# A change to a kernel

A Trainium2 kernel in raw Bass. Each change is traced through the code before it is run; then its result is given, and at the end why.

## The inputs

From the reference program:

~~~python
D_MODEL = 1024
BATCH = 1
SEQ = 256
DEPTH = 1
D_POOL = D_MODEL
POOL_GROUPS = 4
POOL_GROUP_DIM = D_POOL // POOL_GROUPS
POOL_WINDOWS = (2, 4, 8, 16)
D_MLSTM = D_MODEL
MLSTM_HEADS = 4
HEAD_DIM = D_MLSTM // MLSTM_HEADS
N_DIRS = 2
CONV_WIDTH = 5
CHUNK = 128
N_BRANCHES = 2
EPS = 1e-6
NEG_INIT = -1e30
SPLIT_SIZES = (D_POOL, D_POOL, D_MLSTM, D_MLSTM, D_MLSTM, D_MLSTM, D_MLSTM,
               2 * N_DIRS * MLSTM_HEADS, D_MODEL, D_MODEL)
D_IN = 2 * D_POOL + 5 * D_MLSTM + 2 * N_DIRS * MLSTM_HEADS + N_BRANCHES * D_MODEL
DEPTH_2 = 2
NORM_EPS = 1e-6
ROPE_THETA = 10000.0
Q_BLOCK = 128
A_HEADS = 8
A_HEAD_DIM = 64
IDX_HEADS = 8
IDX_DIM = 64
DSA_TOPK_MAX = 256
B_HEADS = 8
B_HEAD_DIM = 64
MOBA_BLOCK = 256
MOBA_TOPK = 3
MOBA_Q_CHUNK = 16
EVEN_IN_COLS = int(sum(EVEN_COLS))
EVEN_SPLITS = tuple(int(c) for c in np.cumsum(EVEN_COLS)[:-1])
EVEN_OUT_COLS = A_HEADS * A_HEAD_DIM + B_HEADS * B_HEAD_DIM
C_HEADS = 16
C_NOPE = 64
C_ROPE = 32
C_V = 64
def setup_inputs(seed=0):
    out = dict(first_inputs(seed))
    for name, value in second_inputs(seed + 1).items():
        if name != "x":
            out[name + "_2"] = value
    return out
def setup_inputs(seed=0):
    import zlib
    import numpy as np
    out = dict(_drawn_inputs(seed))
    spreads = {}
    factors = {'conv_qk_b': 6.537,
     'b_igate': 8.0,
     'attn_norm_2': 3.763,
     'ffn_norm_2': 8.0,
     'final_norm_2': 2.863,
     'mla_q_norm_2': 8.0,
     'mla_kv_norm_2': 8.0,
     'peer_w_q_2': 3.795,
     'peer_sub_keys_2': 3.802,
     'peer_u_2': 4.185,
     'peer_v_2': 3.783}
    for name, (base, spread) in spreads.items():
        noise = np.random.default_rng([zlib.crc32(name.encode()), seed]).standard_normal(out[name].shape)
        drawn = base * np.exp(spread * noise) if base else spread * noise
        out[name] = __import__('jax').numpy.asarray(drawn.astype(out[name].dtype))
    for name, factor in factors.items():
        out[name] = (out[name] * factor).astype(out[name].dtype)
    return out
~~~

## The kernel

This version passes the check below. Parts that the changes do not touch are left out, as marked.

~~~python
from contextlib import ExitStack
import numpy as np
import concourse.bass as bass
from concourse import mybir
F32 = mybir.dt.float32
F32R = mybir.dt.float32r
F16 = mybir.dt.float16
B16 = mybir.dt.bfloat16
I32 = mybir.dt.int32
U32 = mybir.dt.uint32
ALU = mybir.AluOpType
ACT = mybir.ActivationFunctionType
AX = mybir.AxisListType
P = 128
S = 256
# ... lines 16 to 35 left out
TOPK = S // 4
# ... lines 37 to 45 left out
PH, NKEYS, PK = 8, 128, 16
TILE = MLA_COLS
SLOTS = 4
# ... lines 49 to 58 left out
for _name, _width in (("ident", P), ("causal", SC), ("freq64", 32), ("freq32", 16), ("iota", NKEYS)):
# ... lines 60 to 66 left out
TILES = ([("w_proj_pool", j, D) for j in range(KT)]
# ... lines 68 to 72 left out
         + [("peer_u0", j, D) for j in range(NKEYS)] + [("peer_v0", j, D) for j in range(NKEYS)]
# ... lines 74 to 79 left out
         + [("peer_u1", j, D) for j in range(NKEYS)] + [("peer_v1", j, D) for j in range(NKEYS)])
# ... lines 81 to 160 left out
def const(g, name, rows=P):
    a = CST[name]
    width = {"ident": P, "causal": SC, "freq64": 32, "freq32": 16, "iota": NKEYS}[name]
# ... lines 164 to 240 left out
def first_layer(nc, g, ins):
    sb = g["sb"] = g["carver"]()
    sem, bank, x, wbuf = g["sem"], g["bank"], g["x"], g["wbuf"]
    with ExitStack() as own:
# ... lines 245 to 300 left out
        n_hi_done, n_lo_done, in_hi_done, in_lo_done, piece_done, bank_free, low_kept = (
            sem(n) for n in ("n_hi_done", "n_lo_done", "in_hi_done", "in_lo_done", "piece_done", "bank_free", "low_kept"))
# ... lines 303 to 318 left out
        with nc.Block() as block:
# ... lines 320 to 337 left out
            def _(pe):
# ... lines 339 to 353 left out
                with pe.Fori(0, NSEC) as i:
                    for j in range(PIECES):
                        b, e, slot = j // 4, j // 2 % 2, j % SLOTS_IN
                        pe.wait_ge(in_lo_done, PIECES * i + j + 1)
                        if j % 4 == 0:
                            pe.wait_ge(bank_free, 4 * i + b + 1)
# ... lines 360 to 378 left out
            def _(act):
                act.sem_inc(bank_free, 2)
# ... lines 381 to 429 left out
                for j in range(PIECES):
# ... lines 431 to 434 left out
                    elif j % 8 == 2:
                        part = section("o")[:, j // 2 - 1:j // 2 + 3, :]
                        act.wait_ge(bank_free, 2 + 4 * (SEC["o"] + 1))
# ... lines 438 to 451 left out
                act.wait_ge(bank_free, 2 + 4 * NSEC)
# ... lines 453 to 475 left out
            def _(dve):
# ... lines 477 to 499 left out
                def add_parts(i, b):
                    part = proj[:, bass.ds(i * KT + 2 * b, 2), :]
                    dve.wait_ge(low_kept, 4 * i + b + 1)
                    nc.vector.tensor_tensor(part, bank[:, 2 * (b % 2):2 * (b % 2) + 2, S:2 * S], part, ALU.add).then_inc(bank_free, 1)
# ... lines 504 to 563 left out
                dve.wait_ge(bank_free, 2 + 4 * 2)
# ... lines 565 to 591 left out
                dve.wait_ge(bank_free, 2 + 4 * (SEC["z_b"] + 1))
# ... lines 593 to 648 left out
def mlstm_layer(nc, g, ins, b):
# ... lines 650 to 660 left out
    logs, decay, weighted = (
# ... lines 662 to 684 left out
    def tensor(pe):
# ... lines 686 to 717 left out
        def numerators(u):
# ... lines 719 to 724 left out
            for t in range(NT):
                seen = range(t, NT) if back else range(t + 1)
                for st in seen:
                    last = nc.tensor.matmul(bank[:, 2 * (u % 2) + t, 0:HD + 1], weighted[u % 2][:, st, t * P:(t + 1) * P],
# ... lines 729 to 758 left out
    def vector(dve):
# ... lines 760 to 787 left out
        def weigh(u):
# ... lines 789 to 792 left out
            nc.vector.scalar_tensor_tensor(out=weighted[u % 2].rearrange("p s t -> p (s t)"), in0=bank[:, 4, :],
# ... lines 794 to 1123 left out
def even_layer(nc, g, ins):
# ... lines 1125 to 1152 left out
    ROUNDS = TOPK // 8
# ... lines 1154 to 1289 left out
    def vector(dve):
# ... lines 1291 to 1337 left out
        def between(n):
# ... lines 1339 to 1341 left out
            rounds = ((0,), (1,), (2,), (3,), (4, 5), (6, 7))[n] if n <= last else ()
            for r in rounds:
                select_round(r)
            if n == last:
                dve.wait_ge(select, 1 + 4 * ROUNDS)
# ... lines 1347 to 1599 left out
def expert_layer(nc, g, ins, i):
# ... lines 1601 to 1606 left out
    M_NEXT = M_V + NKEYS
    HALVES = 2 * PH
    PICKS = PH * PK
    STEP = 2 * SLOTS
    ROUNDS = NKEYS // STEP
    HALF = NKEYS // 2
    GROUP = 8
    WEIGHT_ONE = 4096.0
    NGROUP = S // GROUP
    TURN_BANKS = (0, 1, 4, 5)
    hidden_at = sb.at()
    hidden = sb(f"{tag}_hidden", [P, NKEYS, S])
    picks_T = sb(f"{tag}_picks_T", [P, 4, S], F16)
    PAIRS = GROUP // 2
    wide = sb(f"{tag}_wide", [P, NKEYS, 2], F16)
    is_first = [sb(f"{tag}_is_first{b}", [P, PAIRS, HALF, 2], F16) for b in range(2)]
    hot_first = [sb(f"{tag}_hot_first{b}", [P, 2, PAIRS, HALF, 2], F16) for b in range(2)]
    hot_second = [sb(f"{tag}_hot_second{b}", [P, PAIRS, NKEYS, 2], F16) for b in range(2)]
# ... lines 1625 to 1627 left out
    keys = flat(16, 24).rearrange("p (j n) -> p j n", n=NKEYS)
# ... lines 1629 to 1636 left out
    lo_done, hi_done, used = g["lo_done"], g["hi_done"], g["used"]
# ... lines 1638 to 1643 left out
    bank_free = sem(f"{tag}_bank_free")
    half_step, best_step, pick_step, soft_step, exps_done, picks_turned, picks_kept = (
        sem(f"{tag}_{n}") for n in ("half_step", "best_step", "pick_step", "soft_step", "exps_done", "picks_turned", "picks_kept"))
    first_done, hots_done, weights_done, weighted = (
        [sem(f"{tag}_{n}{h}") for h in range(2)] for n in ("first_done", "hots_done", "weights_done", "weighted"))
# ... lines 1649 to 1664 left out
    def load_table(sp, table, base):
        with sp.Fori(0, ROUNDS) as r:
            for j in range(STEP):
                sp.wait_ge(lo_done, STEP * r + base + j - SLOTS + 1)
                sp.dma_start(ring[:, (base + j) % SLOTS, 0:D], table[bass.ds(STEP * r + j, 1), :, :].rearrange("a p c -> p (a c)")).then_inc(
                    g["ring_loaded"][(base + j) % SLOTS], DMA)
    def sync(sp):
        for j in range(STEP):
# ... lines 1673 to 1676 left out
        for j in range(STEP, HALVES):
# ... lines 1678 to 1683 left out
    def one_hots(dve, half, n, b, first_done, done):
# ... lines 1685 to 1689 left out
        nc.vector.tensor_tensor(hot_second[b][:, :, :, :], wide[:, :, :].unsqueeze(1).to_broadcast([P, PAIRS, NKEYS, 2]),
                                pairs(1, NKEYS), ALU.is_equal).then_inc(done, 1)
# ... lines 1692 to 1695 left out
    def weights(pe, n, b, hots_done, weighted, done):
        pe.wait_ge(hots_done, 2 * (n + 1))
        pe.wait_ge(weighted, n + 1)
# ... lines 1699 to 1704 left out
    def weigh(dve, half, n, b, weights_done, weighted):
        dve.wait_ge(weights_done, n + 1)
        part = hidden[:, half * HALF:(half + 1) * HALF, bass.ds(GROUP * n, GROUP)]
        nc.vector.scalar_tensor_tensor(out=part, in0=bank[:, 2 + b, 0:GROUP * HALF].rearrange("p (m a) -> p a m", m=GROUP),
                                       scalar=1.0 / WEIGHT_ONE, in1=part, op0=ALU.mult, op1=ALU.mult).then_inc(weighted, 1)
    MANY, ROUNDS_MANY, WEIGHING = 6, 2, 7
    def groups_behind(q, j, many):
        first = MANY * q if many else MANY * ROUNDS_MANY + STEP // 2 * (q - ROUNDS_MANY)
        at_ = ([0], [1], [], [2], [3], [], [4], [5])[j] if many else ([0], [], [1], [], [2], [], [3], [])[j]
        return [(first + n, n % 2) for n in at_]
    FIRST_WEIGHING = ROUNDS - WEIGHING
    at = 0
    def piece(n, dt=F32):
        nonlocal at
        at += n
        return scratch[:, at - n:at].bitcast(dt) if dt is not F32 else scratch[:, at - n:at]
    half_best = [piece(HALVES * PK).rearrange("p (j k) -> p j k", k=PK) for t in range(NT)]
    half_index = [piece(HALVES * PK, U32).rearrange("p (j k) -> p j k", k=PK) for t in range(NT)]
    half_key = [piece(HALVES * PK).rearrange("p (j k) -> p j k", k=PK) for t in range(NT)]
    best = [piece(PICKS).rearrange("p (h k) -> p h k", k=PK) for t in range(NT)]
    below = [piece(PICKS).rearrange("p (h k) -> p h k", k=PK) for t in range(NT)]
    place = [piece(PICKS, U32).rearrange("p (h k) -> p h k", k=PK) for t in range(NT)]
    nibble = piece(PICKS, U32).rearrange("p (h k) -> p h k", k=PK)
    chosen = piece(PICKS).rearrange("p (h k) -> p h k", k=PK)
    pick = piece(NT * 3 * PICKS).rearrange("p (t j c) -> p t j c", t=NT, j=3)
    total = piece(NT * PH).rearrange("p (t h) -> p t h", t=NT)
    def tensor(pe):
        def turn_x(k):
            if k % 4 == 0:
                x_ready(pe, k // 4)
            turn_columns(nc, g, pe, lambda t, k: x[:, t, k * P:(k + 1) * P], k, TURN_BANKS[k % 4], ns["turned"])
        for k in range(4):
            turn_x(k)
        def seed(t):
            for c in range(2):
                nc.tensor.matmul(sums(t, c), ident, x[:, t, c * CHUNK:(c + 1) * CHUNK], start=True, stop=False, skip_group_check=True)
        def turn_normed(first):
            for k in range(first, first + 4):
                turn_columns(nc, g, pe, lambda t, k: xn[:, t, k * P:(k + 1) * P], k, TURN_BANKS[k % 4], xn_turned)
        def parts_ready(k):
            pe.wait_ge(ns["part_lo"], k + 1)
            if k < 4:
                turn_x(k + 4)
        x_ready(pe, 1)
        seed(1)
        for j in range(HALVES):
            if j >= 4 and j % 2 == 0:
                pe.wait_ge(q_kept, j // 2 - 1)
            columns_product(nc, pe, g, M_Q + j, bank[:, 2 + j // 2 % 2, (j % 2) * S:(j % 2 + 1) * S], q_hi, q_lo,
                            None if j else parts_ready)
            if j == 6:
                pe.wait_ge(xn_done, NT)
                turn_normed(0)
            if j == 9:
                pe.wait_ge(h_lo_done, 4)
                turn_normed(4)
        pe.wait_ge(h_lo_done, KT)
        seed(0)
        pe.wait_ge(q_kept, HALVES // 2)
        pe.wait_ge(keys_loaded, DMA)
        pe.wait_ge(h_lo_done, KT)
        for t in range(NT):
            for j in range(HALVES):
                if t and j % 4 == 0:
                    pe.wait_ge(sc_kept[j // 4 % 2], j // 8 + 1)
                last = nc.tensor.matmul(bank[:, j // 4, (j % 4) * P:(j % 4 + 1) * P], q_T[:, j, t * P:(t + 1) * P],
                                        keys[:, j, :], start=True, stop=True)
                if j % 4 == 3:
                    last.then_inc(sc_done, 1)
        pe.sem_inc(weighted[0], 2)
        for n in range(2):
            pe.wait_ge(sc_kept[n], 4)
        def experts(r, j):
            a, b, slot = STEP * r + j, j // 2 % 2, (M_U + j) % SLOTS
            pe.wait_ge(lo_done, a + M_U + 1)
            if j % 2 == 0:
                pe.wait_ge(bank_free, STEP // 2 * r + j // 2 + 1)
            for k in range(KT):
                last = three_products(nc, bank[:, b, (j % 2) * S:(j % 2 + 1) * S], tile_hi[:, slot, :], tile_lo[:, slot, :],
                                      h_hi[:, k, :], h_lo[:, k, :], k, k == 0, k == KT - 1)
            last.then_inc(used, 1)
        def weighing(first, end, many):
            with pe.Fori(first, end) as q:
                for j in range(STEP):
                    experts(q + FIRST_WEIGHING, j)
                    for n, b in groups_behind(q, j, many):
                        weights(pe, n, b, hots_done[0], weighted[0], weights_done[0])
        with pe.Fori(0, FIRST_WEIGHING) as r:
            for j in range(STEP):
                experts(r, j)
        pe.wait_ge(soft_step, 4 * NT)
        for j in range(3):
# ... lines 1797 to 1803 stand in the diff
        def values(r, j, ends):
            a, slot = STEP * r + j, (M_V + j) % SLOTS
            pe.wait_ge(lo_done, a + M_V + 1)
            pe.wait_ge(w_lo_done, a + 1)
            for c in range(2):
                cols = slice(c * CHUNK, (c + 1) * CHUNK)
                for t in range(NT):
                    last = three_products(nc, sums(t, c), hidden_hi[:, j % SLOTS, :], hidden_lo[:, j % SLOTS, :], tile_hi[:, slot, cols],
                                          tile_lo[:, slot, cols], t, False, False, skip_group_check=True)
                if ends and c == 0:
                    last.then_inc(v_half, 1)
            last.then_inc(used, 1)
        def values_weighing(first, end, many):
            with pe.Fori(first, end) as q:
                for j in range(STEP):
                    values(q, j, False)
                    for n, b in groups_behind(q, j, many):
                        weights(pe, n, b, hots_done[1], weighted[1], weights_done[1])
        values_weighing(0, ROUNDS_MANY, True)
        values_weighing(ROUNDS_MANY, WEIGHING, False)
        with pe.Fori(WEIGHING, ROUNDS - 1) as r:
            for j in range(STEP):
                values(r, j, False)
        for j in range(STEP):
            values(ROUNDS - 1, j, j == STEP - 1)
    def scalar(act):
        for k in range(KT):
            turned_hi(nc, g, act, q_hi, k, TURN_BANKS[k % 4], gain, ns["turned"], ns["part_hi"])
        squares_scalar(nc, g, act, ns, x_ready, junk, square_sum)
        root_scalar(nc, act, ns, quarter[:, :], half_root[:, :])
        for j in range(HALVES):
            if j == 7:
                for k in range(4):
                    turned_hi(nc, g, act, h_hi, k, TURN_BANKS[k % 4], gain, xn_turned, h_hi_done)
            if j == 10:
                for k in range(4, KT):
                    turned_hi(nc, g, act, h_hi, k, TURN_BANKS[k % 4], gain, xn_turned, h_hi_done)
            if j % 2:
                act.wait_ge(used, M_Q + j + 1)
                nc.scalar.activation(q_T[:, j - 1:j + 1, :].rearrange("p a t -> p (a t)"), bank[:, 2 + j // 2 % 2, :], ACT.Copy).then_inc(q_kept, 1)
            round_tile(nc, act, g, M_Q + j + SLOTS)
        act.wait_ge(ns["rstd_step"], 4)
        for f in range(1, 8, 2):
            act.wait_ge(sc_done, f + 1)
            nc.scalar.activation(half_scores[:, f // 4, (f % 4) * 4:(f % 4) * 4 + 4, :].rearrange("p j n -> p (j n)"),
                                 bank[:, f % 4, :], ACT.Copy, scale=rstd[:, f // 4:f // 4 + 1]).then_inc(sc_kept[1], 1)
        act.sem_inc(bank_free, 2)
        def rounded_u(r, j):
            slot = (M_U + j) % SLOTS
            act.wait_ge(g["ring_loaded"][slot], DMA * (2 * r + (M_U + j + SLOTS) // SLOTS + 1))
            nc.scalar.activation(tile_hi[:, slot, 0:D], ring[:, slot, 0:D], ACT.Copy).then_inc(hi_done, 1)
        def gelu(r, q):
            act.wait_ge(used, STEP * r + 2 * q + M_U + 2)
            nc.scalar.activation(hidden[:, bass.ds(STEP * r + 2 * q, 2), :].rearrange("p a t -> p (a t)"),
                                 bank[:, q % 2, :], ACT.Gelu).then_inc(bank_free, 1)
        def tile(r, j):
            if j % 2:
                gelu(r, j // 2)
            else:
                act.wait_ge(used, STEP * r + j + M_U + 1)
            rounded_u(r, j)
        def rounds(first, end):
            with act.Fori(first, end) as r:
                for j in range(STEP):
                    tile(r, j)
        rounds(0, FIRST_WEIGHING - 1)
# ... lines 1870 to 1881 stand in the diff
            act.wait_ge(g["ring_loaded"][slot], DMA * (2 * r + (M_V + j + SLOTS) // SLOTS + 1))
            nc.scalar.activation(tile_hi[:, slot, 0:D], ring[:, slot, 0:D], ACT.Copy).then_inc(hi_done, 1)
            hidden_rounded(STEP * r + j + SLOTS, j % SLOTS)
        with act.Fori(0, WEIGHING) as r:
            for j in range(STEP):
                value_tile(r, j)
        for j in range(STEP):
            if STEP * WEIGHING + j + SLOTS == HALF:
                act.wait_ge(weighted[1], 2 + NGROUP)
            value_tile(WEIGHING, j)
        with act.Fori(WEIGHING + 1, ROUNDS - 1) as r:
            for j in range(STEP):
                value_tile(r, j)
        for j in range(SLOTS):
            value_tile(ROUNDS - 1, j)
        for j in range(SLOTS - 1):
            round_tile(nc, act, g, M_NEXT + j)
        if i == 0:
            for c in range(2):
                v_ready(act, c)
                nc.scalar.activation(x[:, 0, c * CHUNK:(c + 1) * CHUNK], sums(0, c), ACT.Copy).then_inc(x_done[0], 1)
            round_tile(nc, act, g, M_NEXT + SLOTS - 1)
    def vector(dve):
        for k in range(KT):
            turned_lo(nc, g, dve, q_lo, q_hi, k, TURN_BANKS[k % 4], gain, ns["part_hi"], ns["part_lo"])
            if k == 3:
                rest_tile(nc, dve, g, M_Q + SLOTS - 1)
        root_vector(nc, dve, ns, square_sum[:, :], quarter[:, :], half_root[:, :], rstd[:, :])
        for t in range(NT):
            nc.vector.tensor_scalar(xn[:, t, :], x[:, t, :], rstd[:, t:t + 1], None, ALU.mult).then_inc(xn_done, 1)
        for j in range(HALVES - 1):
            if j == 7:
                for k in range(4):
                    turned_lo(nc, g, dve, h_lo, h_hi, k, TURN_BANKS[k % 4], gain, h_hi_done, h_lo_done)
            if j == 10:
                for k in range(4, KT):
                    turned_lo(nc, g, dve, h_lo, h_hi, k, TURN_BANKS[k % 4], gain, h_hi_done, h_lo_done)
            rest_tile(nc, dve, g, M_Q + j + SLOTS)
        for f in range(0, 8, 2):
            dve.wait_ge(sc_done, f + 1)
            nc.vector.tensor_scalar(half_scores[:, f // 4, (f % 4) * 4:(f % 4) * 4 + 4, :].rearrange("p j n -> p (j n)"),
                                    bank[:, f % 4, :], rstd[:, f // 4:f // 4 + 1], None, ALU.mult).then_inc(sc_kept[0], 1)
        rest_tile(nc, dve, g, M_Q + HALVES - 1 + SLOTS)
        def rest(a, slot):
            slot = (M_U + slot) % SLOTS
            dve.wait_ge(hi_done, a + M_U + 1)
            nc.vector.tensor_tensor(tile_lo[:, slot, 0:D], ring[:, slot, 0:D], tile_hi[:, slot, 0:D].bitcast(F32), ALU.subtract).then_inc(lo_done, 1)
        tiles = SLOTS
        def next_rest():
            nonlocal tiles
            if tiles < (FIRST_WEIGHING - 1) * STEP:
                rest(tiles, tiles % SLOTS)
                tiles += 1
        def top16(step, base, cells, every):
            n = len(cells)
            for half in range(2):
                cols = slice(8 * half, 8 * half + 8)
                for c, (row, val, idx) in enumerate(cells):
                    if half:
                        dve.wait_ge(step, base + 2 * n + c + 1)
                    nc.vector.max(val[:, cols], row).then_inc(step, 1)
                    if c % every == every - 1:
                        next_rest()
                now = base + 3 * n * half
                for c, (row, val, idx) in enumerate(cells):
                    dve.wait_ge(step, now + c + 1)
                    nc.vector.max_index(idx[:, cols], val[:, cols], row).then_inc(step, 1)
                    if c % every == every - 1:
                        next_rest()
                if half == 0:
                    for c, (row, val, idx) in enumerate(cells):
                        dve.wait_ge(step, now + n + c + 1)
                        nc.vector.match_replace(row, val[:, cols], row, GONE).then_inc(step, 1)
                        if c % every == every - 1:
                            next_rest()
            return base + 5 * n
        halves, heads, picked = 0, 0, 0
        for t in range(NT):
            for n in range(2):
                dve.wait_ge(sc_kept[n], 4)
            halves = top16(half_step, halves, [(half_scores[:, t, j, :], half_best[t][:, j, :], half_index[t][:, j, :])
                                               for j in range(HALVES)], 8)
            def after(ins_):
                nonlocal picked
                picked += 1
                ins_.then_inc(pick_step, 1)
                dve.wait_ge(pick_step, picked)
            dve.wait_ge(half_step, halves)
            after(nc.vector.tensor_copy(half_key[t], half_index[t]))
            work = half_scores[:, t, :, :].rearrange("p j n -> p (j n)").rearrange("p (h a b) -> p h a b", h=PH, a=PK)
            by_half = half_best[t].rearrange("p (h c) k -> p h c k", c=2)
            after(nc.vector.tensor_tensor(work, by_half[:, :, 0, :].unsqueeze(3).to_broadcast([P, PH, PK, PK]),
                                          by_half[:, :, 1, :].unsqueeze(2).to_broadcast([P, PH, PK, PK]), ALU.add))
            next_rest()
            sums_of = work.rearrange("p h a b -> p h (a b)")
            heads = top16(best_step, heads, [(sums_of[:, h, :], best[t][:, h, :], place[t][:, h, :]) for h in range(PH)], 4)
            dve.wait_ge(best_step, heads)
            nc.vector.tensor_tensor(below[t], best[t], best[t][:, :, 0:1].to_broadcast([P, PH, PK]), ALU.subtract).then_inc(soft_step, 1)
            key_of = half_key[t].rearrange("p (h c) k -> p h c k", c=2)
            iota = const(g, "iota")[:, 0:PK].unsqueeze(1).unsqueeze(1).to_broadcast([P, PH, PK, PK])
            for c, (op, operand) in enumerate(((ALU.logical_shift_right, 4), (ALU.bitwise_and, PK - 1))):
                after(nc.vector.tensor_scalar(nibble, place[t], operand, None, op))
                after(nc.vector.tensor_copy(chosen, nibble))
                after(nc.vector.tensor_tensor(work, chosen.unsqueeze(3).to_broadcast([P, PH, PK, PK]), iota, ALU.is_equal))
                next_rest()
                after(nc.vector.tensor_tensor(work, work, key_of[:, :, c, :].unsqueeze(2).to_broadcast([P, PH, PK, PK]), ALU.mult))
                next_rest()
                after(nc.vector.tensor_reduce(pick[:, t, c, :].rearrange("p (h k) -> p h k", k=PK), work, AX.X, ALU.add))
                next_rest()
        while tiles < (FIRST_WEIGHING - 1) * STEP:
            next_rest()
        ready = FIRST_WEIGHING * STEP
        for a in range(ready - STEP, ready - STEP + SLOTS - 1):
            rest(a, a % SLOTS)
        for t in range(NT):
            dve.wait_ge(exps_done, t + 1)
            nc.vector.tensor_reduce(total[:, t, :], below[t], AX.X, ALU.add).then_inc(soft_step, 1)
        dve.wait_ge(soft_step, 2 * NT)
        for t in range(NT):
            nc.vector.reciprocal(total[:, t, :], total[:, t, :]).then_inc(soft_step, 1)
        dve.wait_ge(soft_step, 3 * NT)
        for t in range(NT):
            nc.vector.tensor_tensor(pick[:, t, 2, :].rearrange("p (h k) -> p h k", k=PK), below[t],
                                    total[:, t, :].unsqueeze(2).to_broadcast([P, PH, PK]), ALU.mult).then_inc(soft_step, 1)
        for a in range(ready - STEP + SLOTS - 1, ready + 2):
            rest(a, a % SLOTS)
        nc.vector.tensor_copy(wide[:, :, :], const(g, "iota").unsqueeze(2).to_broadcast([P, NKEYS, 2])).then_inc(picks_kept, 1)
        dve.wait_ge(picks_turned, 3)
        nc.vector.tensor_scalar(picks_T[:, 2, :], bank[:, 3, 0:S], WEIGHT_ONE, None, ALU.mult).then_inc(picks_kept, 1)
        for j in range(2):
            nc.vector.tensor_copy(picks_T[:, j, :], bank[:, 2, j * S:(j + 1) * S]).then_inc(picks_kept, 1)
        dve.wait_ge(picks_kept, 2)
        nc.vector.scalar_tensor_tensor(out=picks_T[:, 3, :], in0=bank[:, 3, 0:S], scalar=WEIGHT_ONE, in1=picks_T[:, 2, :],
                                       op0=ALU.mult, op1=ALU.subtract).then_inc(picks_kept, 1)
        dve.wait_ge(picks_kept, 5)
        dve.wait_ge(bank_free, 2 + HALF // 2)
        one_hots(dve, 0, 0, 0, first_done[0], hots_done[0])
        def weighing(q, many, last):
            for j in range(STEP):
                if not (last and j >= STEP - 2):
                    rest(STEP * (q + FIRST_WEIGHING) + j + 2, (j + 2) % SLOTS)
                for n, b in groups_behind(q, j, many):
                    if not (last and n == NGROUP - 1):
                        one_hots(dve, 0, n + 1, 1 - b, first_done[0], hots_done[0])
                    weigh(dve, 0, n, b, weights_done[0], weighted[0])
        with dve.Fori(0, ROUNDS_MANY) as q:
            weighing(q, True, False)
        with dve.Fori(ROUNDS_MANY, WEIGHING - 1) as q:
            weighing(q, False, False)
        weighing(WEIGHING - 1, False, True)
        def value_rest(a, slot, tile_slot):
            dve.wait_ge(hi_done, a + M_V + 1)
            nc.vector.tensor_tensor(tile_lo[:, tile_slot, 0:D], ring[:, tile_slot, 0:D], tile_hi[:, tile_slot, 0:D].bitcast(F32), ALU.subtract).then_inc(lo_done, 1)
            dve.wait_ge(w_hi_done, a + 1)
            part = hidden[:, bass.ds(a, 1), :].rearrange("p a t -> p (a t)")
            nc.vector.tensor_tensor(hidden_lo[:, slot, :], part, hidden_hi[:, slot, :].bitcast(F32), ALU.subtract).then_inc(w_lo_done, 1)
# ... lines 2038 to 2043 stand in the diff
                for n, b in groups_behind(q, j, many):
                    if not (last and n == NGROUP - 1):
                        one_hots(dve, 1, n + 1, 1 - b, first_done[1], hots_done[1])
                    weigh(dve, 1, n, b, weights_done[1], weighted[1])
        with dve.Fori(0, ROUNDS_MANY) as q:
            values_weighing(q, True, False)
        with dve.Fori(ROUNDS_MANY, WEIGHING - 1) as q:
            values_weighing(q, False, False)
        values_weighing(WEIGHING - 1, False, True)
        with dve.Fori(WEIGHING, ROUNDS - 1) as r:
            for j in range(STEP):
                value_rest(STEP * r + j + 2, (j + 2) % SLOTS, (M_V + j + 2) % SLOTS)
        for a in range(NKEYS - STEP + 2, NKEYS):
            value_rest(a, a % SLOTS, (M_V + a) % SLOTS)
        for j in range(SLOTS - 1):
            rest_tile(nc, dve, g, M_NEXT + j)
        if i == 0:
            for c in range(2):
                v_ready(dve, c)
                nc.vector.tensor_copy(x[:, 1, c * CHUNK:(c + 1) * CHUNK], sums(1, c)).then_inc(x_done[1], 1)
    return {"sync": sync, "tensor": tensor, "scalar": scalar, "vector": vector}
def last_norm(nc, g, ins, out):
    sb, sem = g["carver"](), g["late_sem"]
    sums, v_ready = g["sums"], g["v_ready"]
    row_loaded, square_done, std_done, rstd_step, scaled, stored = (
        sem("f_" + n) for n in ("row_loaded", "square_done", "std_done", "rstd_step", "scaled", "stored"))
    y_done = [sem(f"f_y_done{t}") for t in range(NT)]
    sb("f_hidden", [P, NKEYS, S])
    sb("f_picks", [P, 4 * S], F16)
    gain = sb("f_gain", [P, D])
    root_warm = sb("f_root_warm", [P, 1])
    junk, y = (g["carver"]()(f"f_{n}", [P, NT, D]) for n in ("junk", "y"))
    half_sum, square_sum, half_root, rstd = (sb(f"f_{n}", [P, NT, 2] if n == "half_sum" else [P, NT])
                                             for n in ("half_sum", "square_sum", "half_root", "rstd"))
    tokens = out.rearrange("(t p) d -> p t d", p=P)
    def sync(sp):
        sp.wait_ge(g["lo_done"], len(TILES))
        sp.dma_start(gain[:, :], ins["rows"][ROW_FINAL:ROW_FINAL + 1, :].to_broadcast([P, D])).then_inc(row_loaded, DMA)
        for t in range(NT):
            sp.wait_ge(y_done[t], t + 1)
            sp.dma_start(tokens[:, t, :], y[:, t, :]).then_inc(stored, DMA)
        sp.wait_ge(stored, DMA * NT)
    def tensor(pe):
        pass
    def scalar(act):
        act.wait_ge(g["cst_loaded"], DMA)
        nc.scalar.activation(root_warm[:, :], const(g, "ident")[:, 0:1], ACT.Sqrt)
        for c in range(2):
            v_ready(act, c)
            for t in range(NT):
                nc.scalar.activation(junk[:, t, c * CHUNK:(c + 1) * CHUNK], sums(t, c), ACT.Square,
                                     accum_out=half_sum[:, t, c:c + 1]).then_inc(square_done, 1)
        act.wait_ge(std_done, 2)
        nc.scalar.activation(half_root[:, :], square_sum[:, :], ACT.Sqrt).then_inc(std_done, 1)
        act.wait_ge(rstd_step, 4)
        act.wait_ge(scaled, NT + 1)
        nc.scalar.activation(y[:, 0, :], y[:, 0, :], ACT.Copy, scale=rstd[:, 0:1]).then_inc(y_done[0], 1)
    def vector(dve):
        def weigh_row(c, t):
            cols = slice(c * CHUNK, (c + 1) * CHUNK)
            dve.wait_ge(square_done, NT * c + t + 1)
            nc.vector.tensor_tensor(y[:, t, cols], sums(t, c), gain[:, cols], ALU.mult).then_inc(scaled, 1)
        dve.wait_ge(row_loaded, DMA)
        for t in range(NT):
            weigh_row(0, t)
        dve.wait_ge(square_done, 2 * NT)
        nc.vector.tensor_tensor(square_sum[:, :], half_sum[:, :, 0], half_sum[:, :, 1], ALU.add).then_inc(std_done, 1)
        dve.wait_ge(std_done, 1)
        nc.vector.tensor_scalar(square_sum[:, :], square_sum[:, :], 0.25 / D, 0.25 * EPS, ALU.mult, ALU.add).then_inc(std_done, 1)
        weigh_row(1, 0)
        dve.wait_ge(std_done, 3)
        inverse_root(nc, dve, rstd_step, square_sum[:, :], half_root[:, :], rstd[:, :])
        nc.vector.scalar_tensor_tensor(out=y[:, 1, CHUNK:D], in0=sums(1, 1), scalar=rstd[:, 1:2], in1=gain[:, CHUNK:D],
                                       op0=ALU.mult, op1=ALU.mult).then_inc(y_done[1], 1)
        dve.wait_ge(scaled, NT + 1)
        nc.vector.tensor_scalar(y[:, 1, 0:CHUNK], y[:, 1, 0:CHUNK], rstd[:, 1:2], None, ALU.mult).then_inc(y_done[1], 1)
    return {"sync": sync, "tensor": tensor, "scalar": scalar, "vector": vector}
def tiled(w, cols):
    k, n = w.shape
    return np.ascontiguousarray(w.reshape(k // P, P, n // cols, cols).transpose(1, 2, 0, 3).reshape(P, n // cols, -1))
# ... lines 2124 to 2129 left out
def shape_constants():
# ... lines 2131 to 2134 left out
    cst = np.concatenate([np.eye(P), causal, wide * freq[0], wide * freq[1], wide * np.arange(NKEYS)], 1)
# ... lines 2136 to 2145 left out
def layout(a):
# ... lines 2147 to 2189 left out
    for i in range(2):
        out[f"peer_q{i}"] = columns_tiles(a["peer_w_q_2"][i])
        out[f"sub_keys{i}"] = a["peer_sub_keys_2"][i].reshape(2 * PH, NKEYS, P).transpose(2, 0, 1)
        out[f"peer_u{i}"] = a["peer_u_2"][i].reshape(NKEYS, NKEYS, KT, P).transpose(0, 3, 2, 1).reshape(NKEYS, P, -1)
        out[f"peer_v{i}"] = a["peer_v_2"][i].reshape(NKEYS, NKEYS, D)
# ... lines 2195 to 2206 left out
~~~

## The check

Each version is built for the chip and then run in the instruction-level simulator with its race detector on. The run must end, and the outputs must be finite and agree with the reference within bounds. A version can fail by a data race, a semaphore race, a deadlock, NaN or inf, wrong values, a read of memory that it has not written, or a refusal by the build. The simulator fills memory that was never written with NaN and refuses most reads of bytes that still belong to an earlier tile. The race detector takes semaphore waits and drains, with what follows from them, as order. Queue order serves between TensorE's matmuls and transposes, except in the row-tile case below; on another engine it does not order a compute instruction's write after an earlier compute instruction's read, whatever the distance. It also counts as data races, when nothing orders them, two engines on one PSUM bank and 32-partition quadrant, reads included; two matmuls from different row tiles of one tiling mode into one bank and quadrant; and two Pool instructions in which different Q7 cores both read or both write the same 16 partitions, the cores being counted from each operand's start partition. A wait on an engine's compute instruction covers its earlier compute instructions. Most reads of SBUF or PSUM bytes last written under another tensor's name are refused, padding included.

## Change 1, to the kernel above

~~~diff
--- before.py
+++ after.py
@@ -1797,7 +1797,6 @@
             for t in range(NT):
                 last = nc.tensor.transpose(bank[:, 2 + j // 2, (j % 2) * S + t * P:(j % 2) * S + (t + 1) * P], pick[:, t, j, :], ident)
             last.then_inc(picks_turned, 1)
-        pe.wait_ge(picks_kept, 5)
         weighing(0, ROUNDS_MANY, True)
         weighing(ROUNDS_MANY, WEIGHING, False)
         pe.sem_inc(weighted[1], 2)
@@ -1870,12 +1869,15 @@
         act.wait_ge(soft_step, NT)
         for t in range(NT):
             nc.scalar.activation(below[t], below[t], ACT.Exp).then_inc(exps_done, 1)
-        rounds(FIRST_WEIGHING - 1, ROUNDS)
+        rounds(FIRST_WEIGHING - 1, ROUNDS - 1)
         def hidden_rounded(a, slot):
             nc.scalar.activation(hidden_hi[:, slot, :], hidden[:, bass.ds(a, 1), :].rearrange("p a t -> p (a t)"), ACT.Copy).then_inc(w_hi_done, 1)
-        act.wait_ge(weighted[0], 2 + NGROUP)
-        for a in range(SLOTS):
-            hidden_rounded(a, a)
+        for j in range(STEP):
+            if j == STEP - 1:
+                act.wait_ge(weighted[0], 2 + NGROUP)
+                for a in range(SLOTS):
+                    hidden_rounded(a, a)
+            tile(ROUNDS - 1, j)
         def value_tile(r, j):
             slot = (M_V + j) % SLOTS
             act.wait_ge(used, STEP * r + j + M_V + 1)
@@ -2038,6 +2040,7 @@
         for a in range(2):
             value_rest(a, a, (M_V + a) % SLOTS)
         one_hots(dve, 1, 0, 0, first_done[1], hots_done[1])
+        dve.wait_ge(bank_free, 2 + NKEYS // 2)
         def values_weighing(q, many, last):
             for j in range(STEP):
                 value_rest(STEP * q + j + 2, (j + 2) % SLOTS, (M_V + j + 2) % SLOTS)
~~~

### Trace

**Step 1. The hunks.**
- Hunk 1 (tensor) removes `pe.wait_ge(picks_kept, 5)` before `weighing`. It concerns banks 2 and 3, and `hots_done[0]`, `weighted[0]`.
- Hunk 2 (scalar) ends the looped rounds at `ROUNDS - 1`. It unrolls round 15 and puts the `weighted[0]` wait and four `hidden_rounded` calls before `tile(15, 7)`. It touches `hidden`, `hidden_hi`, `tile_hi`, banks 0 and 1, and `bank_free`, `hi_done`, `w_hi_done`.
- Hunk 3 (vector) adds `dve.wait_ge(bank_free, 2 + NKEYS // 2)`, which is 66, after `one_hots(dve, 1, 0, ...)`.

Constants: SLOTS 4, STEP 8, ROUNDS 16, HALF 64, NGROUP 32, FIRST_WEIGHING 9, WEIGHING 7.

**Step 2. Hunk 1: can a matmul overwrite banks 2 or 3 while VectorE still copies the turned picks?** The transposes write `bank[:, 2 + j // 2, ...]`. VectorE reads both banks into `picks_T`, and the last of these reads takes `picks_kept` to 5: `wide` 1, row 2 makes 2, rows 0 and 1 make 4, row 3 makes 5. The next TensorE writers of those banks are the `weights` calls, whose output `weigh` reads at `bank[:, 2 + b, ...]`. They begin with `pe.wait_ge(hots_done, 2 * (n + 1))`. Only `one_hots` increments `hots_done[0]`, and its first call follows `dve.wait_ge(picks_kept, 5)`. The value 2 for group 0 therefore implies that all reads ended.

**Step 3. What may run early after the removal?** `experts(9, 0)` may now precede the pick copies. It writes `bank[:, b, ...]` with b = `j // 2 % 2`, so bank 0 or 1 only, under its `bank_free` wait. Its gelu on ScalarE can now write `hidden` rows 72 and up earlier. Could those bytes be shared with scratch that is still being read? The `pick` reads are TensorE transposes before the experts, and the used count behind that gelu covers them. The VectorE arithmetic on `below` and `total` ends by `soft_step` 4·NT, for which TensorE waits first. After that VectorE reads banks 2 and 3, `wide`'s constant, `picks_T` and weight tiles. No pick scratch remains in use.

**Step 4. Hunk 2, trip counts.** `rounds(8, 15)` covers rounds 8 to 14, and the Python loop covers round 15 with j = 0..7, so gelus and `rounded_u` occur once each as before. `gelu` with r = 15 uses `bass.ds(120 + 2 * q, 2)`, an integer form that `value_tile(WEIGHING, j)` also gives to `bass.ds`. Operands and dtypes are unchanged.

**Step 5. Does the moved `weighted[0]` wait of 34 depend on `tile(15, 7)`, making a cycle?** The count is 2 from `pe.sem_inc` plus 32 from `weigh`. On the last trip q = 6 the first group is 12 + 4·(6 − 2) = 28, with groups at j = 0, 2, 4, 6. Group 31 is at j = 6. TensorE issues `weights(31)` after `experts(15, 6)` and before `experts(15, 7)`.

`experts(15, 6)` needs `bank_free` ≥ 60 + 3 + 1 = 64. That is the preset 2 plus 62 gelus; the 62nd is `gelu(15, 1)`, in `tile(15, 3)`. It also needs `lo_done` M_U + 127, from `rest(126)` at VectorE's j = 4.

`rest(126)` needs `hi_done` M_U + 127. A `rounded_u(15, j)` handles tile 124 + j, because its ring count is SLOTS ahead; so `tile(15, 2)` supplies it. `rest(127)` needs `tile(15, 3)`. All of these precede the moved wait.

**Step 6. Does ScalarE reach the moved wait?** `tile(15, 5)` runs `gelu(15, 2)`, which waits for `used` ≥ M_U + 126, i.e. `experts(15, 5)`. `tile(15, 6)` waits for M_U + 127, i.e. `experts(15, 6)`. Both experts were shown reachable. VectorE's `weigh(31)` then needs only `weights_done[0]` 32. With `last`, j = 6 does no `rest`. The wait is met.

**Step 7. The added VectorE wait, 66.** It needs 64 gelus, the last in `tile(15, 7)`. That tile waits for `used` M_U + 128, from `experts(15, 7)`, which waits for `lo_done` M_U + 128, from `rest(127)`, already issued. Between `weighted[0]` and the gelu ScalarE runs only four rounding copies. `rounded_u(15, 7)` loads the fourth value tile, whose DMA waits for `lo_done` M_V, the same `rest(127)`.

Before the new wait, VectorE's two `value_rest` calls need `hi_done` M_V + 1 and M_V + 2, from `tile(15, 4)` and `tile(15, 5)`, and `w_hi_done` 1 and 2, from the moved roundings. `one_hots` for half 1 was preceded by the last half-0 weigh. No cycle closes.

**Step 8. Hidden rows.** The moved roundings read rows 0..3. ScalarE gelued them in round 0 and VectorE weighed them in place; `weighted[0]` ≥ 34 covers the last weigh. Previously `w_hi_done` also implied that every gelu was complete. Now `w_hi_done` 1..4 comes before `gelu(15, 3)`, which writes rows 126 and 127. Could half 1's `weigh` read them too soon? Its first call is in `values_weighing`, after `dve.wait_ge(bank_free, 66)`. Since only ScalarE increments `bank_free`, 66 means every gelu finished. This also rules out a wait met by different increments.

**Step 9. Tile slots and rounded buffers.** `value_rest(0)` overwrites the `tile_lo` slot of U tile 124; `hi_done` M_V + 1 follows ScalarE's wait for `experts(15, 4)`. `value_rest(1)` follows the wait for `experts(15, 5)`. `hidden_hi` and `hidden_lo` slots 0..3 get their first writes of the layer here. Rewrites in `value_tile` still wait for `used` from `values`, which waits for `w_lo_done`.

The allocation of `hidden_hi` and `hidden_lo` is left out. If they shared bytes with `h_hi` or `h_lo`, `experts(15, 7)` could collide, but no printed line shows that.

**Step 10. Banks at the transition.** `gelu(15, 3)` reads bank 1, and `values` writes through `sums`. Half 1's `weights(0)` writes bank 2 after `hots_done[1]` ≥ 2, incremented after `weigh(31)` on VectorE, so the half-0 reads of banks 2 and 3 are over. The skill page on PSUM makes bank × quadrant the unit of collision, and this order keeps those pairs apart.

**Step 11. Weighing.** No printed line leads to a race, a cycle or a changed value. The riskiest new access is half 1's `weigh` on rows 126 and 127, closed by the added `bank_free` wait of 66. The unseen placement of `hidden_hi` is the remaining doubt. The forecast is a pass.

Verdict before the run: it passes the check (chance of passing: 84 in 100).

### Result

The version passed the check. It also gave the right result on a Trainium2 chip.

## Why change 1 passed

A near version failed with a data race:

~~~text
RaceCondition: Single-core race (core 0)
READ(e0_hidden_1746) without proper synchronization with prior op WRITE(e0_hidden_1746) which is Activation instruction #645, but this READ is only synchronized with Activation instructions through #643.
Prior Instruction I-9896 : ACT Activation wait:S[used]>=200 out=[dt.float32@e0_hidden_1746_set+32256:[[32768, 128], [1, 512]]] in=[dt.float32@bank_set+512:[[4096, 128], [1, 512]], 0, 1, 0] func=ActivationFunctionType.Gelu  update:S[e0_bank_free]++1
[cut]
~~~

From that version to this one:

~~~diff
--- before.py
+++ after.py
@@ -2041,4 +2041,5 @@
             value_rest(a, a, (M_V + a) % SLOTS)
         one_hots(dve, 1, 0, 0, first_done[1], hots_done[1])
+        dve.wait_ge(bank_free, 2 + NKEYS // 2)
         def values_weighing(q, many, last):
             for j in range(STEP):
~~~

The risky spot is half 1's first `weigh`. The change moves the four `hidden_rounded` calls ahead of `tile(ROUNDS - 1, j)` for the last j, so `w_hi_done` no longer implies that `gelu(15, 3)` has ended. `weigh(dve, 1, 0, ...)` reads and rewrites `hidden` rows 64 to 127, rows 126 and 127 included. The added `dve.wait_ge(bank_free, 2 + NKEYS // 2)` asks for 66: the preset 2 plus 64 gelus, each incrementing once, so the last one has finished.

The near version lacks only that line. Its message names a write of `e0_hidden` at +32256, which is 126 × 256, from bank_set+512 (bank 1), under `S[used]>=200`: `gelu(15, 3)`, with M_U equal to 72. The reader is cut off; it is likely that `weigh`, whose preceding `value_rest(2, ...)` waits for `w_hi_done` 3. That covers ScalarE through `hidden_rounded(2, 2)`, two instructions before the gelu, matching #643 against #645.

The rule, from the message, is that a read must be synchronized with the prior write; the line that does it is in the code.

Removing `pe.wait_ge(picks_kept, 5)` is harmless: `weights` waits on `hots_done[0]`, whose first increment follows VectorE's own `dve.wait_ge(picks_kept, 5)`.

The trace in hindsight. The forecast was right. Step 8 decided it: it found that `w_hi_done` had lost its cover of the last gelu and closed that with the 66 count, the very pair the near version's message likely shows. Recounted and holding: 64 for `experts(15, 6)` with the 62nd gelu in `tile(15, 3)`, first group 28, 34 for `weighted[0]`, and `rest(126)` and `rest(127)` fed by `tile(15, 2)` and `tile(15, 3)`. Step 9 left the placement of `hidden_hi` and `hidden_lo` open; the pass settles it for the simulator, and the right chip result agrees. Steps 3 and 10 also leaned on left-out lines, the body of `one_hots` and the placement of `sums`.

To carry over. When a producer's later work is moved behind an increment that consumers used as proof of it, recount what that increment now covers, and check that each reader of the late bytes waits on a count that includes the last write.
